# A change to a kernel

A Trainium2 kernel in Tile for eight cores. Each change is traced through the code before it is run; then its result is given, and at the end why.

## The inputs

From the reference program:

~~~python
D_MODEL = 2048
BATCH = 1
SEQ = 512
DEPTH = 1
N_META = 16
EPS = 1e-6
MLA_HEADS = 16
Q_LORA = 512
KV_LORA = 512
QK_NOPE = 128
QK_ROPE = 64
V_HEAD = 128
ROPE_THETA = 10000.0
Q_BLOCK = 128
SSM_WIDTH = 1024
SSM_GROUP = 16
SSM_GROUPS = SSM_WIDTH // SSM_GROUP
SSM_STATE = 64
DT_MIN = 1e-3
DT_MAX = 1e-1
N_BRANCH = 2
D_FF = -(-8 * D_MODEL // (3 * 256)) * 256
OFF_Q = Q_LORA
OFF_KV = OFF_Q + KV_LORA
OFF_KR = OFF_KV + QK_ROPE
OFF_U = OFF_KR + SSM_WIDTH
IN_WIDTH = OFF_U + N_BRANCH * D_MODEL
kernel_name = "hybrid_mla_s5_gated_block"
~~~

The reference program's inputs, by name, type and shape, before any split over the cores:

~~~text
x: bfloat16 [1, 512, 2048]
meta_tokens: bfloat16 [16, 2048]
norm_mix: bfloat16 [1, 2048]
w_in: bfloat16 [1, 2048, 6208]
norm_q: bfloat16 [1, 512]
w_q_up: bfloat16 [1, 512, 3072]
norm_kv: bfloat16 [1, 512]
w_kv_up: bfloat16 [1, 512, 4096]
w_attn_proj: bfloat16 [1, 2048, 2048]
ssm_lambda_re: bfloat16 [1, 64, 64]
ssm_lambda_im: bfloat16 [1, 64, 64]
ssm_log_step: bfloat16 [1, 64]
ssm_b_re: bfloat16 [1, 64, 64, 16]
ssm_b_im: bfloat16 [1, 64, 64, 16]
ssm_c_re: bfloat16 [1, 64, 16, 64]
ssm_c_im: bfloat16 [1, 64, 16, 64]
ssm_d: bfloat16 [1, 64, 16]
w_glu_val: bfloat16 [1, 1024, 2048]
w_glu_gate: bfloat16 [1, 1024, 2048]
w_out: bfloat16 [1, 2048, 2048]
norm_ffn: bfloat16 [1, 2048]
w_ffn_gate: bfloat16 [1, 2048, 5632]
w_ffn_up: bfloat16 [1, 2048, 5632]
w_ffn_down: bfloat16 [1, 5632, 2048]
norm_final: bfloat16 [2048]
~~~

## The kernel

This version passes the check below. Parts that the changes do not touch are left out, as marked.

~~~python
import math
import numpy as np
import concourse.bass as bass
from concourse import mybir
AF = mybir.ActivationFunctionType
ALU = mybir.AluOpType
AX = mybir.AxisListType
BF = mybir.dt.bfloat16
HF = mybir.dt.float16
F32 = mybir.dt.float32
ALL = ("core_a", "core_b", "hbm")
GROUPS = [list(range(8))]
D = 2048
T = 528
NT = 512
NM = 16
EPS = 1e-6
OFF_KR = 1024
OFF_U = 1088
OFF_G = 2112
FF = 704
NC = 132
INV2PI = 0.15915494309189535
TWOPI = 6.283185
MAGIC = 12582912.0
NEG = -1.0e30
def input_shard_spec():
    return {
        "w_q_up": (None, None, ALL),
        "w_kv_up": (None, None, ALL),
        "w_attn_proj": (None, None, ALL),
        "ssm_lambda_re": (None, ALL, None),
        "ssm_lambda_im": (None, ALL, None),
        "ssm_log_step": (None, ALL),
        "ssm_b_re": (None, ALL, None, None),
        "ssm_b_im": (None, ALL, None, None),
        "ssm_c_re": (None, ALL, None, None),
        "ssm_c_im": (None, ALL, None, None),
        "ssm_d": (None, ALL, None),
        "w_glu_val": (None, None, ALL),
        "w_glu_gate": (None, None, ALL),
        "w_out": (None, None, ALL),
        "norm_ffn": (None, ALL),
        "w_ffn_gate": (None, None, ALL),
        "w_ffn_up": (None, None, ALL),
        "w_ffn_down": (None, None, ALL),
        "norm_final": (ALL,),
    }
class Arena:
    def __init__(self, pool, limit):
        self.pool, self.limit, self.used = pool, limit, []
    def __call__(self, name, shape, dtype, life):
        size = int(np.prod(shape[1:])) * mybir.dt.size(dtype)
        size = (size + 31) // 32 * 32
        a, b = life
        busy = sorted((o, o + s) for o, s, x, y in self.used if not (y < a or b < x))
        off = 0
        for lo, hi in busy:
            if off + size <= lo:
                break
            off = max(off, hi)
        assert off + size <= self.limit, f"SBUF full at {name}: {off + size}"
        self.used.append((off, size, a, b))
        return self.pool.tile(shape, dtype, name=name, tag=name, offset=off)
def _host_tables():
    half = 32
    freqs = (10000.0 ** (-np.arange(half, dtype=np.float32) / half)).astype(np.float32)
    ang = np.arange(T, dtype=np.float32)[:, None] * freqs[None, :]
    c, s = np.cos(ang).T, np.sin(ang).T
    cos = np.concatenate([c, c, c, c], 0)
    sin = np.concatenate([-s, s, -s, s], 0)
    return np.concatenate([cos, sin], 1).astype(np.float16)
ORDERED = {mybir.EngineType.PE, mybir.EngineType.DVE, mybir.EngineType.Activation, mybir.EngineType.Pool}
def kernel(tc, ins, outs):
    with tc.manual_schedule(engines=ORDERED):
        _body(tc, ins, outs)
def _body(tc, ins, outs):
    nc = tc.nc
    out = outs[0]
    V, S, G, PE = nc.vector, nc.scalar, nc.gpsimd, nc.tensor
    pid = nc.partition_id()
    streams = [0]
    def gather(dst, src, pattern="R p f -> S p R f"):
        streams[0] += 1
        with tc.collective(replica_groups=GROUPS, shared_outs=[dst], sems=1, stream=f"s{streams[0] % 4}") as cc:
            (recv,) = cc.sems
            inc = cc.remote_dma_broadcast_einops(dst, src, remote_sem=recv, repeat=pattern)
            cc.wait_inc(recv, inc, acquire=[dst])
    def after(dma, inst):
        tc.add_manual_dep(dma.ins, inst.ins.name,
                          mybir.DependencyInfo(mybir.DependencyClass.Sync, mybir.DependencyReason.DATA), reason="order of loads")
    with tc.sbuf_pool(name="sb", bufs=1) as pool, tc.psum_pool(name="pp", bufs=1) as pp:
        al = Arena(pool, 207 * 1024)
        def P1(name="ps", dtype=F32, w=512):
            return pp.tile([128, w], dtype, tag="ps", bufs=4, name=name)
        def P2(name="ps2", dtype=F32, w=1024):
            return pp.tile([128, w], dtype, tag="ps2", bufs=2, name=name)
        gm = al("gm", [24, 128], BF, (0, 0))
        ident = al("ident", [128, 128], BF, (0, 99))
        identf = al("identf", [128, 128], F32, (0, 1))
        V.memset(ident[:], 0.0)
        V.memset(identf[:], 0.0)
        xm = al("xm", [NM, D], BF, (0, 0))
        warm = al("warm", [128, 512], BF, (0, 0))
        G.memset(warm[:], 0.0)
        for t in (ident, identf):
            G.affine_select(out=t[:], in_=t[:], compare_op=ALU.not_equal, fill=1.0, base=0,
                            pattern=[[-1, 128]], channel_multiplier=1)
        ones = al("ones", [128, 128], BF, (0, 99))
        V.memset(ones[:], 1.0)
        cst = al("cst", [128, 4], F32, (0, 99))
        for i, v in enumerate([EPS, -0.5 * math.log(192.0), 0.25 * TWOPI]):
            V.memset(cst[:, i:i + 1], v)
        c_eps, c_sc, c_q = cst[:, 0:1], cst[:, 1:2], cst[:, 2:3]
        w_in = ins["w_in"]
        xq = [al(f"xq{q}", [128, 4, 512], BF, (0, 0)) for q in range(4)]
        wqkv = [al(f"wqkv{q}", [128, 4, 128], BF, (0, 0)) for q in range(4)]
        def load_x(q):
            nc.sync.dma_start(out=xq[q][:], in_=ins["x"][0, :, 512 * q:512 * q + 512].rearrange("(i p) c -> p i c", p=128))
        def load_w(q):
            nc.sync.dma_start(out=wqkv[q][:], in_=w_in[0, 512 * q:512 * q + 512, bass.ds(pid * 128, 128)].rearrange("(k p) c -> p k c", p=128))
        for f, q in ((load_x, 0), (load_w, 0), (load_x, 1), (load_w, 1), (load_x, 2), (load_w, 2), (load_x, 3), (load_w, 3)):
            f(q)
        nc.scalar.dma_start(out=gm[0:16, :], in_=ins["norm_mix"][0, :].rearrange("(k p) -> k p", p=128))
        nc.scalar.dma_start(out=gm[16:20, :], in_=ins["norm_q"][0, :].rearrange("(k p) -> k p", p=128))
        nc.scalar.dma_start(out=gm[20:24, :], in_=ins["norm_kv"][0, :].rearrange("(k p) -> k p", p=128))
        nc.scalar.dma_start(out=xm[0:NM, :], in_=ins["meta_tokens"][:, :])
        ms = al("ms", [128, 256], BF, (0, 0))
        nc.scalar.dma_start(out=ms[:], in_=ins["meta_tokens"][:, :].rearrange("t (s c) -> (t s) c", s=8))
        S.preload_act_table_set("natural_log_exp_and_others")
        ropetab = nc.inline_tensor(_host_tables(), name="ropetab")
        L4 = (0, 4)
        lre = al("lre", [128, 4], BF, L4)
        lim = al("lim", [128, 4], BF, L4)
        lst = al("lst", [128, 4], BF, L4)
        nc.sync.dma_start(out=lre[:], in_=ins["ssm_lambda_re"][0].rearrange("(j g) n -> (g n) j", g=2))
        nc.sync.dma_start(out=lim[:], in_=ins["ssm_lambda_im"][0].rearrange("(j g) n -> (g n) j", g=2))
        for g2 in range(2):
            nc.sync.dma_start(out=lst[64 * g2:64 * g2 + 64, :], in_=ins["ssm_log_step"][0].rearrange("(j g) -> g j", g=2)[g2:g2 + 1].to_broadcast([64, 4]))
        wu = al("wu", [128, 16, 128], BF, (0, 2))
        def load_u(z):
            nc.sync.dma_start(out=wu[:, 8 * z:8 * z + 8], in_=w_in[0, 1024 * z:1024 * z + 1024, bass.ds(pid * 128 + OFF_U, 128)].rearrange("(k p) c -> p k c", p=128))
        wkr = al("wkr", [128, 16, 64], BF, (0, 2))
        nc.sync.dma_start(out=wkr[:], in_=w_in[0, :, OFF_KR:OFF_U].rearrange("(k p) c -> p k c", p=128))
        ropek = al("ropek", [128, 2, 66], HF, (0, 3))
        nc.sync.dma_start(out=ropek[:], in_=ropetab[:].rearrange("p (a t) -> p a t", a=2)[:, :, bass.ds(pid * 66, 66)])
        load_u(0)
        load_u(1)
        wg = al("wg", [128, 2, 16, 256], BF, (0, 4))
        def load_g(b, z):
            return nc.sync.dma_start(out=wg[:, b, 8 * z:8 * z + 8], in_=w_in[0, 1024 * z:1024 * z + 1024, bass.ds(pid * 256 + OFF_G + b * D, 256)].rearrange("(k p) c -> p k c", p=128))
        load_g(0, 0)
        load_g(0, 1)
        wq = al("wq", [128, 4, 384], BF, (0, 3))
        nc.sync.dma_start(out=wq[:], in_=ins["w_q_up"][0].rearrange("(k p) c -> p k c", p=128))
        bre = al("bre", [128, 4, 16], BF, L4)
        bim = al("bim", [128, 4, 16], BF, L4)
        cn = [al(f"cn{i}", [128, 2, 64], BF, L4) for i in range(2)]
        dbf = al("dbf", [128, 4], BF, L4)
        rope = al("rope", [128, 2, NT], HF, (0, 3))
        rope_d = lambda: nc.sync.dma_start(out=rope[:], in_=ropetab[:].rearrange("p (a t) -> p a t", a=2)[:, :, NM:T])
        selm = al("selm", [128, 16], F32, (0, 1))
        V.memset(selm[:], 1.0)
        G.affine_select(out=selm[:], in_=selm[:], compare_op=ALU.is_ge, fill=0.0, base=0, pattern=[[-8, 16]], channel_multiplier=1)
        G.affine_select(out=selm[:], in_=selm[:], compare_op=ALU.is_ge, fill=0.0, base=7, pattern=[[8, 16]], channel_multiplier=-1)
        wps = P1("wps")
        for _ in range(6):
            PE.matmul(wps[:], lhsT=warm[:, 0:128], rhs=warm[:], start=True, stop=True)
        gmf = al("gmf", [128, 24], F32, (0, 4))
        gmb = al("gmb", [128, 16], BF, (0, 2))
        glatf = al("glatf", [128, 1], F32, (0, 1))
        xT = al("xT", [128, 16, T], BF, (0, 2))
        hT = al("hT", [128, 16, T], BF, (1, 4))
        ss = al("ss", [128, 4, 4], F32, (0, 1))
        ssm = al("ssm", [128, 1], F32, (0, 1))
        junk = al("junk", [128, 512], BF, (0, 1))
        junk2 = al("junk2", [128, 512], BF, (0, 1))
        lat_ps = P2("latps")
        wqg = []
        def lat_mm(k):
            for c in range(2):
                PE.matmul(lat_ps[:, 512 * c:512 * c + 264], lhsT=wqg[k // 4][:, k % 4, :], rhs=xT[:, k, 264 * c:264 * c + 264],
                          start=(k == 0), stop=(k == 15))
        def square(q, i):
            S.activation(junk[:], xq[q][:, i, :], AF.Square, accum_out=ss[:, i, q:q + 1])
        mylat = al("mylat", [128, T + 76], HF, (0, 1))
        G.memset(mylat[:, T + 10:T + 76], 0.0)
        identh = al("identh", [128, 128], HF, (0, 3))
        V.tensor_copy(identh[:], ident[:])
        sst = al("sst", [128, 5], F32, (0, 1))
        V.memset(sst[:], 1.0)
        tri = al("tri", [128, 128], BF, (0, 4))
        Wr = al("Wr", [128, 4, 7, 32], BF, L4)
        Wi = al("Wi", [128, 4, 7, 32], BF, L4)
        ctr = al("ctr", [128, 4, 32], BF, L4)
        cti = al("cti", [128, 4, 32], BF, L4)
        qr = al("qr", [128, 2, NT], HF, (0, 4))
        vv = al("vv", [128, 5, 256], BF, (0, 4))
        pw = al("pw", [128, 8], F32, L4)
        cio = al("cio", [128, NC + 4], F32, L4)
        ioi = al("ioi", [128, NC], mybir.dt.int32, L4)
        def two(ap):
            return ap.rearrange("p (c n) -> p c n", c=2)
        def tiny(name, w=4):
            return al(name, [128, w], F32, L4)
        lr, li, st = tiny("lr"), tiny("li"), tiny("st")
        lrs, ph, kk_, tau, tau4 = tiny("lrs"), tiny("ph"), tiny("kk"), tiny("tau"), tiny("tau4")
        tm, lm, mg = tiny("tm", 28), tiny("lm", 28), tiny("mg", 28)
        cs, rn = tiny("cs", 56), tiny("rn", 56)
        rn4 = tiny("rn4")
        rb = al("rb", [128, T], F32, (1, 4))
        latsq = al("latsq", [128, T], BF, (1, 1))
        def v4(ap, b):
            return ap.rearrange("p (j m) -> p j m", j=4)
        def bc(ap, m):
            return ap.unsqueeze(2).to_broadcast([128, 4, m])
        den, t1, t2, nr = tiny("den"), tiny("t1"), tiny("t2"), tiny("nr")
        df = tiny("df")
        def scale_w(q):
            t = al(f"wqg{q}", [128, 4, 128], HF, (0, 0))
            G.tensor_tensor(t[:], wqkv[q][:], gmb[:, 4 * q:4 * q + 4].unsqueeze(2).to_broadcast([128, 4, 128]), ALU.mult)
            wqg.append(t)
        def s5_chain():
            m7 = pw[:, 0:7].unsqueeze(1).to_broadcast([128, 4, 7])
            S.activation(st[:], lst[:], AF.Exp)
            G.tensor_copy(lr[:], lre[:])
            G.tensor_copy(li[:], lim[:])
            G.tensor_tensor(ph[:], li[:], st[:], ALU.mult)
            G.tensor_tensor(lrs[:], lr[:], st[:], ALU.mult)
            G.tensor_scalar(kk_[:], ph[:], INV2PI, MAGIC, ALU.mult, ALU.add)
            G.tensor_tensor(v4(lm[:], 7), bc(lrs[:], 7), m7, ALU.mult)
            G.tensor_scalar(kk_[:], kk_[:], MAGIC, None, ALU.subtract)
            for c in (6.28125, 1.9340515136718750e-03, 1.2556659146887157e-06):
                G.tensor_scalar(t1[:], kk_[:], -c, None, ALU.mult)
                G.tensor_tensor(ph[:], t1[:], ph[:], ALU.add)
            G.tensor_scalar(tau[:], ph[:], INV2PI, None, ALU.mult)
            G.tensor_scalar(tau4[:], tau[:], 4.0, None, ALU.mult)
            G.tensor_tensor(v4(tm[:], 7), bc(tau[:], 7), m7, ALU.mult)
            G.tensor_scalar(rn4[:], tau4[:], MAGIC, None, ALU.add)
            G.tensor_scalar(cs[:, 0:28], tm[:], 0.25, None, ALU.add)
            G.tensor_scalar(rn4[:], rn4[:], MAGIC, None, ALU.subtract)
            G.tensor_copy(cs[:, 28:56], tm[:])
            G.tensor_tensor(tau4[:], tau4[:], rn4[:], ALU.subtract)
            G.tensor_scalar(rn[:], cs[:], MAGIC, None, ALU.add)
            G.tensor_scalar(rn[:], rn[:], MAGIC, None, ALU.subtract)
            G.tensor_tensor(cs[:], cs[:], rn[:], ALU.subtract)
        G.memset(tri[:], 0.0)
        G.affine_select(out=tri[:], in_=tri[:], compare_op=ALU.is_ge, fill=NEG, base=0,
                        pattern=[[-1, 128]], channel_multiplier=1)
        for t in (ctr, cti):
            G.memset(t[:], 0.0)
        G.memset(vv[:, 0, :], 0.0)
        for i, v in enumerate((1, 2, 3, 4, 3, 2, 1)):
            G.memset(pw[:, i:i + 1], float(v))
        G.iota(ioi[:], pattern=[[1, NC]], base=1, channel_multiplier=0)
        G.tensor_copy(cio[:, 0:NC], ioi[:])
        for k in range(16):
            q, kk = divmod(k, 4)
            tp = P1("tp", BF, 1024)
            for i in range(4):
                PE.transpose(tp[:, 128 * i:128 * i + 128], xq[q][:, i, 128 * kk:128 * kk + 128], ident[:])
            if kk == 0:
                for i in range((3, 3, 3, 3)[q]):
                    square(q, i)
                if q == 0:
                    S.activation(junk[:, 0:256], ms[:], AF.Square, accum_out=ssm[:])
            V.tensor_copy(xT[:, k, NM:T], tp[:, 0:NT])
            if k == 1:
                gps_ = P1("gmps", BF, 1024)
                PE.transpose(gps_[:, 0:24], gm[:], ident[0:24, 0:24])
                V.tensor_copy(gmb[:], gps_[:, 0:16])
                V.tensor_copy(gmf[:], gps_[:, 0:24])
                V.tensor_copy(glatf[:], gmf[:, bass.ds(pid + 16, 1)])
            if k == 1:
                tm_ = P1("tpm", BF, 1024)
                for m in range(16):
                    PE.transpose(tm_[:, NM * m:NM * m + NM], xm[:, 128 * m:128 * m + 128], ident[0:NM, 0:NM])
                for _ in range(2):
                    PE.matmul(wps[:], lhsT=warm[:, 0:128], rhs=warm[:], start=True, stop=True)
                V.tensor_copy(xT[:, :, 0:NM], tm_[:, 0:256].rearrange("p (k t) -> p k t", k=16))
            if k in (4, 8, 12):
                scale_w(q)
                if q == 1:
                    G.memset(Wr[:], 0.0)
            if k == 1:
                scale_w(0)
            if k == 13:
                s5_chain()
                G.memset(Wi[:], 0.0)
                G.memset(qr[:], 0.0)
            if kk == 1:
                for i in (3,):
                    V.scalar_tensor_tensor(junk2[:], xq[q][:, i, :], 1.0, xq[q][:, i, :], ALU.mult, ALU.mult, accum_out=ss[:, i, q:q + 1])
            if k == 12:
                psm = P1("psm")
                PE.matmul(psm[0:16, 0:1], lhsT=selm[:], rhs=ssm[:, 0:1], start=True, stop=True)
                V.tensor_copy(sst[0:16, 0:1], psm[0:16, 0:1])
            if k == 13:
                V.tensor_reduce(sst[:, 1:5], ss[:], AX.X, ALU.add)
                lnt = al("lnt", [128, 5], F32, (0, 1))
                rbt = al("rbt", [128, 5], F32, (0, 1))
                rb2t = al("rb2t", [128, 5], F32, (0, 3))
                rbp = al("rbp", [128, 2, 5], BF, (0, 1))
                S.activation(lnt[:], sst[:], AF.Ln, bias=c_eps, scale=1.0 / D)
                S.activation(rbt[:], lnt[:], AF.Exp, scale=-0.5)
                S.activation(rb2t[:], lnt[:], AF.Exp, scale=-1.0)
            for n in (k - 4,):
                if n >= 0:
                    lat_mm(n)
        V.tensor_copy(rbp[:, 0, :], rbt[:])
        V.tensor_tensor(rbp[:, 1, :], rbt[:], rbp[:, 0, :], ALU.subtract)
        lat_mm(12)
        lat_mm(13)
        lat_mm(14)
        lat_mm(15)
        ebm, eb = P1("ebm"), P1("eb")
        for z in range(2):
            PE.matmul(ebm[:, 0:NM], lhsT=rbp[:, z, 0:1].to_broadcast([128, 128]), rhs=ident[:, 0:NM], start=(z == 0), stop=(z == 1))
        for i in range(4):
            for z in range(2):
                PE.matmul(eb[:, 128 * i:128 * i + 128], lhsT=rbp[:, z, i + 1:i + 2].to_broadcast([128, 128]), rhs=ident[:], start=(z == 0), stop=(z == 1))
        latv = two(lat_ps[:])[:, :, 0:264]
        def hT_on(E, k):
            if E is S:
                S.activation(hT[:, k, :], xT[:, k, :], AF.Copy, scale=gmf[:, k:k + 1])
            else:
                V.tensor_scalar(hT[:, k, :], xT[:, k, :], gmf[:, k:k + 1], None, ALU.mult)
        hT_on(S, 3)
        hT_on(S, 4)
        S.activation(rb[:, 0:NM], ebm[:, 0:NM], AF.Copy)
        S.activation(rb[:, NM:264], eb[:, 0:248], AF.Copy)
        S.activation(rb[:, 264:T], eb[:, 248:512], AF.Copy)
        S.activation(two(latsq[:]), latv, AF.Square)
        hT_on(V, 0)
        wkg = al("wkg", [128, 16, 128], HF, (1, 2))
        V.tensor_tensor(wkg[:, :, 0:64], wkr[:], gmb[:].unsqueeze(2).to_broadcast([128, 16, 64]), ALU.mult)
        V.tensor_copy(wkg[:, :, 96:128], wkg[:, :, 0:32])
        V.tensor_copy(wkg[:, :, 64:96], wkg[:, :, 32:64])
        hT_on(V, 1)
        hT_on(V, 2)
        hT_on(V, 5)
        kr_ps = P1("krps")
        u_ps = P2("ups")
        order = [0, 3, 4, 1, 2, 8, 5, 6, 7, 9, 10, 15, 14, 11, 13, 12]
        def u_mm(n):
            k = order[n]
            for c in range(2):
                PE.matmul(u_ps[:, 512 * c:512 * c + 264], lhsT=wu[:, k, :], rhs=hT[:, k, 264 * c:264 * c + 264],
                          start=(n == 0), stop=(n == 15))
        hT_on(S, 8)
        for n in range(3):
            u_mm(n)
        for k in range(16):
            PE.matmul(kr_ps[:, 0:66], lhsT=wkg[:, k, :], rhs=xT[:, k, bass.ds(pid * 66, 66)], start=(k == 0), stop=(k == 15))
            if k == 10:
                u_mm(3)
        ka = al("ka", [64, 66], F32, (1, 3))
        kb = al("kb", [64, 66], F32, (1, 3))
        V.scalar_tensor_tensor(mylat[:, 0:264], lat_ps[:, 0:264], glatf[:, 0:1], rb[:, 0:264], ALU.mult, ALU.mult)
        V.scalar_tensor_tensor(mylat[:, 264:T], lat_ps[:, 512:776], glatf[:, 0:1], rb[:, 264:T], ALU.mult, ALU.mult)
        for k in (6, 7):
            hT_on(V, k)
        V.tensor_tensor(ka[:], kr_ps[0:64, 0:66], ropek[0:64, 0, :], ALU.mult)
        V.tensor_tensor(kb[:], kr_ps[64:128, 0:66], ropek[64:128, 1, :], ALU.mult)
        CH = [(0, 128)] + [(NM + 128 * i, NM + 128 * i + 128) for i in range(4)]
        st_ps = P1("stps")
        for c, (a, b) in enumerate(CH):
            PE.matmul(st_ps[:, c:c + 1], lhsT=latsq[:, a:b], rhs=ones[:, 0:1], start=True, stop=True)
        V.tensor_tensor(ka[:], ka[:], kb[:], ALU.add)
        mst = mylat[:, T:T + 10].bitcast(BF).rearrange("p (c z) -> p c z", z=2)
        V.tensor_copy(mst[:, :, 0], st_ps[:, 0:5])
        V.tensor_tensor(mylat[0:64, T + 10:T + 76], ka[:], rb[0:64, bass.ds(pid * 66, 66)], ALU.mult)
        mylat_i = V.tensor_tensor(mst[:, :, 1], st_ps[:, 0:5], mst[:, :, 0], ALU.subtract)
        lat = al("lat", [128, 8, T + 76], HF, (1, 3))
        gather(lat[:], mylat[:])
        S.activation(mg[:], lm[:], AF.Exp)
        for k in (9, 10, 11, 12):
            hT_on(S, k)
        hT_on(V, 15)
        hT_on(V, 14)
        hT_on(V, 13)
        for n in range(4, 16):
            u_mm(n)
        wqs = al("wqs", [128, 4, 128], BF, (0, 3))
        wqp = al("wqp", [128, 4, 128], BF, (0, 3))
        after(nc.sync.dma_start(out=bre[:], in_=ins["ssm_b_re"][0].rearrange("(j g) n p -> (g n) j p", g=2)), mylat_i)
        after(nc.sync.dma_start(out=bim[:], in_=ins["ssm_b_im"][0].rearrange("(j g) n p -> (g n) j p", g=2)), mylat_i)
        wkv = al("wkv", [128, 4, 512], BF, (1, 3))
        d = nc.sync.dma_start(out=wkv[:], in_=ins["w_kv_up"][0].rearrange("(k p) c -> p k c", p=128))
        after(d, mylat_i)
        for i, n in enumerate(("ssm_c_re", "ssm_c_im")):
            after(nc.sync.dma_start(out=cn[i][:], in_=ins[n][0].rearrange("g p n -> (g p) n").unsqueeze(1).to_broadcast([128, 2, 64])), mylat_i)
        for t in range(4):
            after(nc.sync.dma_start(out=dbf[32 * t:32 * t + 32, :], in_=ins["ssm_d"][0].rearrange("(j g) p -> (g p) j", g=2)), mylat_i)
        after(rope_d(), mylat_i)
        for b, z in ((1, 0), (1, 1)):
            after(load_g(b, z), mylat_i)
        wgu = [al(f"wgu{c}", [128, 4, 2 * FF], BF, ((4, 4, 5, 5)[c], 7)) for c in range(4)]
        def load_ffn(c, dep, parts=(0, 1, 2)):
            t = wgu[c]
            rows = slice(512 * c, 512 * c + 512)
            g_, u_ = ins["w_ffn_gate"][0, rows, :], ins["w_ffn_up"][0, rows, :]
            for n, (o, src) in enumerate(((t[:, :, 0:FF], g_), (t[:, :, FF:FF + 64], u_[:, 640:704]), (t[:, :, FF + 64:2 * FF], u_[:, 0:640]))):
                if n in parts:
                    d = nc.sync.dma_start(out=o, in_=src.rearrange("(k p) c -> p k c", p=128))
                    after(d, dep)
        krope = al("krope", [128, 8, 66], HF, (2, 4))
        krf = krope[:].rearrange("p r t -> p (r t)")
        uT = al("uT", [128, T], BF, (2, 4))
        U = al("U", [128, 4, NC], BF, (2, 4))
        EC = al("EC", [128, 4 * NC], BF, (1, 4))
        ES = al("ES", [128, 4 * NC], BF, (1, 4))
        tha = al("tha", [128, 4 * NC], F32, (1, 4))
        rnc = al("rnc", [128, 4 * NC], F32, (1, 4))
        rns = al("rns", [128, 4 * NC], F32, (1, 4))
        rho = al("rho", [128, 4, NC], F32, (1, 4))
        def s5_tables():
            V.tensor_tensor(v4(tha[:], NC), tau4[:].unsqueeze(2).to_broadcast([128, 4, NC]),
                            cio[:, 0:NC].unsqueeze(1).to_broadcast([128, 4, NC]), ALU.mult)
            for rr, a in ((rnc, 0.25), (rns, 0.0)):
                V.tensor_scalar(rr[:], tha[:], a, MAGIC, ALU.add, ALU.add)
                V.scalar_tensor_tensor(rr[:], rr[:], MAGIC, tha[:], ALU.subtract, ALU.subtract)
            V.tensor_copy(rho[:], v4(mg[:], 7)[:, :, 3:4].to_broadcast([128, 4, NC]))
            V.memset(rho[:, :, 0:1], 0.0)
            V.tensor_tensor(den[:], lr[:], lr[:], ALU.mult)
            V.tensor_tensor(t2[:], li[:], li[:], ALU.mult)
            V.tensor_tensor(den[:], den[:], t2[:], ALU.add)
            V.reciprocal(den[:], den[:])
        def s5_sin():
            S.activation(cs[:], cs[:], AF.Sin, scale=TWOPI)
            S.activation(EC[:], rnc[:], AF.Sin, scale=-TWOPI, bias=c_q)
            S.activation(ES[:], rns[:], AF.Sin, scale=-TWOPI)
            S.preload_act_table_set("natural_log_exp_and_others")
        ar, ai = tiny("ar", 28), tiny("ai", 28)
        cfr, cfi = tiny("cfr"), tiny("cfi")
        bbr, bbi = al("bbr", [128, 4, 16], F32, L4), al("bbi", [128, 4, 16], F32, L4)
        u1, u2 = al("u1", [128, 4, 16], F32, L4), al("u2", [128, 4, 16], F32, L4)
        u3, u4 = al("u3", [128, 4, 16], F32, L4), al("u4", [128, 4, 16], F32, L4)
        x1, x2 = al("x1", [128, 4, 3, 16], F32, (1, 4)), al("x2", [128, 4, 3, 16], F32, (1, 4))
        x3, x4 = al("x3", [128, 4, 3, 16], F32, (1, 4)), al("x4", [128, 4, 3, 16], F32, (1, 4))
        y1, y2 = al("y1", [128, 4, 4, 32], F32, (1, 4)), al("y2", [128, 4, 4, 32], F32, (1, 4))
        y3, y4 = al("y3", [128, 4, 4, 32], F32, (1, 4)), al("y4", [128, 4, 4, 32], F32, (1, 4))
        Vr = al("Vr", [128, 4, 4, 32], BF, (1, 4))
        Vi = al("Vi", [128, 4, 4, 32], BF, (1, 4))
        Mt = al("Mt", [128, 4, 128], BF, (1, 4))
        Wt = al("Wt", [128, 2, 4, 128], BF, (1, 4))
        def s5_b():
            G.tensor_tensor(ar[:], mg[:], cs[:, 0:28], ALU.mult)
            G.tensor_tensor(ai[:], mg[:], cs[:, 28:56], ALU.mult)
            a1r, a1i = v4(ar[:], 7)[:, :, 0], v4(ai[:], 7)[:, :, 0]
            G.tensor_scalar(nr[:], a1r, -1.0, None, ALU.add)
            G.tensor_tensor(t1[:], nr[:], lr[:], ALU.mult)
            G.tensor_tensor(t2[:], a1i, li[:], ALU.mult)
            G.tensor_tensor(cfr[:], t1[:], t2[:], ALU.add)
            G.tensor_tensor(cfr[:], cfr[:], den[:], ALU.mult)
            G.tensor_tensor(t1[:], a1i, lr[:], ALU.mult)
            G.tensor_tensor(t2[:], nr[:], li[:], ALU.mult)
            G.tensor_tensor(cfi[:], t1[:], t2[:], ALU.subtract)
            G.tensor_tensor(cfi[:], cfi[:], den[:], ALU.mult)
            G.tensor_tensor(u1[:], bc(cfr[:], 16), bre[:], ALU.mult)
            G.tensor_tensor(u2[:], bc(cfi[:], 16), bim[:], ALU.mult)
            G.tensor_tensor(u3[:], bc(cfr[:], 16), bim[:], ALU.mult)
            G.tensor_tensor(u4[:], bc(cfi[:], 16), bre[:], ALU.mult)
            G.tensor_tensor(bbr[:], u1[:], u2[:], ALU.subtract)
            G.tensor_tensor(bbi[:], u3[:], u4[:], ALU.add)
            arb = v4(ar[:], 7)[:, :, 4:7].unsqueeze(3).to_broadcast([128, 4, 3, 16])
            aib = v4(ai[:], 7)[:, :, 4:7].unsqueeze(3).to_broadcast([128, 4, 3, 16])
            br3 = bbr[:].unsqueeze(2).to_broadcast([128, 4, 3, 16])
            bi3 = bbi[:].unsqueeze(2).to_broadcast([128, 4, 3, 16])
            G.tensor_tensor(x1[:], arb, br3, ALU.mult)
            G.tensor_tensor(x2[:], aib, bi3, ALU.mult)
            G.tensor_tensor(x3[:], arb, bi3, ALU.mult)
            G.tensor_tensor(x4[:], aib, br3, ALU.mult)
            for g2 in range(2):
                rows, cols = slice(64 * g2, 64 * g2 + 64), slice(16 * g2, 16 * g2 + 16)
                G.tensor_tensor(Wr[rows, :, 0:3, cols], x1[rows], x2[rows], ALU.subtract)
                G.tensor_copy(Wr[rows, :, 3, cols], bbr[rows])
                G.tensor_tensor(Wi[rows, :, 0:3, cols], x3[rows], x4[rows], ALU.add)
                G.tensor_copy(Wi[rows, :, 3, cols], bbi[rows])
        def s5_c():
            arb = v4(ar[:], 7)[:, :, 0:4].unsqueeze(3).to_broadcast([128, 4, 4, 32])
            aib = v4(ai[:], 7)[:, :, 0:4].unsqueeze(3).to_broadcast([128, 4, 4, 32])
            cr4 = ctr[:].unsqueeze(2).to_broadcast([128, 4, 4, 32])
            ci4 = cti[:].unsqueeze(2).to_broadcast([128, 4, 4, 32])
            G.tensor_copy(df[:], dbf[:])
            G.tensor_tensor(y1[:], arb, cr4, ALU.mult)
            G.tensor_tensor(y2[:], aib, ci4, ALU.mult)
            G.tensor_tensor(y3[:], arb, ci4, ALU.mult)
            G.tensor_tensor(y4[:], aib, cr4, ALU.mult)
            G.tensor_tensor(Vr[:], y1[:], y2[:], ALU.add)
            G.tensor_tensor(Vi[:], y3[:], y4[:], ALU.subtract)
        def s5_dd():
            for j in range(4):
                V.tensor_scalar(dd[:, j, :], ident[:], df[:, j:j + 1], None, ALU.mult)
        def s5_ct():
            ctp = P2("ctp", BF, 2048)
            for i in range(2):
                PE.transpose(ctp[:, 1024 * i:1024 * i + 128], cn[i][:].rearrange("p a n -> p (a n)"), ident[:])
            for i, ct in enumerate((ctr, cti)):
                tp = ctp[:, 1024 * i:1024 * i + 128]
                for g2 in range(2):
                    rows = slice(64 * g2, 64 * g2 + 64)
                    S.activation(ct[rows, :, 16 * g2:16 * g2 + 16],
                                 tp[rows, 0:128].rearrange("p (j c) -> p j c", j=4)[:, :, 16 * g2:16 * g2 + 16],
                                 AF.Copy, scale=1.0 if i == 0 else -1.0)
        def s5_wt():
            for i, w in enumerate((Wr, Wi)):
                tp = P1("wtp", BF, 1024)
                for j in range(4):
                    PE.transpose(tp[:, 128 * j:128 * j + 128], w[:, j, 0:4, :].rearrange("p i c -> p (i c)"), ident[:])
                S.activation(Wt[:, i].rearrange("p j c -> p (j c)"), tp[:, 0:512], AF.Copy)
        mpsl = []
        def s5_mt_mm():
            mps = P1("mps")
            mpsl.append(mps)
            PE.matmul(mps[:], lhsT=ident[:], rhs=dd[:].rearrange("p j c -> p (j c)"), start=True, stop=False)
            for j in range(4):
                for t in range(4):
                    o = mps[:, 128 * j + 32 * t:128 * j + 32 * t + 32]
                    PE.matmul(o, lhsT=Wr[:, j, 3 - t:7 - t, :], rhs=ctr[:, j, :], start=False, stop=False)
                    PE.matmul(o, lhsT=Wi[:, j, 3 - t:7 - t, :], rhs=cti[:, j, :], start=False, stop=(j == 3 and t == 3))
        dd = al("dd", [128, 4, 128], BF, (1, 4))
        def s5_mt():
            S.activation(Mt[:].rearrange("p j c -> p (j c)"), mpsl[0][:], AF.Copy)
        LS = (3, 4)
# ... lines 526 to 530 left out
        def s5_inject():
            for i, dst in enumerate((wrb, wib)):
                ps = P2("wps2")
                for j in range(4):
                    o = 512 * (j // 2) + NC * (j % 2)
                    PE.matmul(ps[:, o:o + NC], lhsT=Wt[:, i, j, :], rhs=U[:, j, :], start=True, stop=True)
                S.activation(two(dst[:]), two(ps[:])[:, :, 0:264], AF.Copy)
        def scan_a():
            V.tensor_tensor(sa[:], wrb[:], EC[:], ALU.mult)
            V.tensor_tensor(sb[:], wib[:], ES[:], ALU.mult)
            G.tensor_tensor(sc[:], wib[:], EC[:], ALU.mult)
            G.tensor_tensor(sd[:], wrb[:], ES[:], ALU.mult)
            V.tensor_tensor(wr2[:], sa[:], sb[:], ALU.add)
            G.tensor_tensor(wi2[:], sc[:], sd[:], ALU.subtract)
        def scan_b(i):
            rf_ = rho[:].rearrange("p j c -> p (j c)")
            V.tensor_tensor_scan((wrb, wib)[i][:], rf_, (wr2, wi2)[i][:], 0.0, ALU.mult, ALU.add)
        def scan_c():
            V.tensor_tensor(sa[:], wrb[:], EC[:], ALU.mult)
            V.tensor_tensor(sb[:], wib[:], ES[:], ALU.mult)
            G.tensor_tensor(sc[:], wrb[:], ES[:], ALU.mult)
            G.tensor_tensor(sd[:], wib[:], EC[:], ALU.mult)
            V.tensor_tensor(Xr[:].rearrange("p j c -> p (j c)"), sa[:], sb[:], ALU.subtract)
        def scan_d():
            V.tensor_tensor(Xi[:].rearrange("p j c -> p (j c)"), sc[:], sd[:], ALU.add)
# ... lines 556 to 558 left out
        def s5_y():
            y_ps = P1("yps")
            for j in range(4):
                o = y_ps[:, 128 * j:128 * j + 128]
                PE.matmul(o, lhsT=Mt[:, j, :], rhs=U[:, j, 4:NC], start=True, stop=False)
                PE.matmul(o, lhsT=Vr[:, j].rearrange("p t c -> p (t c)"), rhs=Xr[:, j, 3:NC - 1], start=False, stop=False)
                PE.matmul(o, lhsT=Vi[:, j].rearrange("p t c -> p (t c)"), rhs=Xi[:, j, 3:NC - 1], start=False, stop=True)
            return y_ps
        def s5_out(y_ps):
            S.activation(gy[:], y_ps[:], AF.Gelu_apprx_tanh)
            for j in range(4):
                for t in range(4):
                    E = (G, V, S, V)[t]
                    r = (E.copy if E is S else E.tensor_copy)(yT[32 * j:32 * j + 32, :].rearrange("p (c t) -> p c t", t=4)[:, :, t],
                                      gy[32 * t:32 * t + 32, 128 * j:128 * j + 128])
            gather(yag[:], yT[:])
            return r
# ... lines 576 to 578 left out
        def gate(n, lo=0, hi=8):
            bj, part_ = divmod(n, 2)
            b, j = divmod(bj, 2)
            if part_ == 0 and lo == 0:
                gate_ps[bj] = P1("gps")
            ps = gate_ps[bj]
            for k in range(8 * part_ + lo, 8 * part_ + hi):
                PE.matmul(ps[:], lhsT=wg[:, b, k, 128 * j:128 * j + 128], rhs=hT[:, k, NM:T], start=(k == 0), stop=(k == 15))
        def gate_out(bj):
            gate_n.append(V.tensor_tensor(zg[:, bj, :], gate_ps[bj][:], rb[:, NM:T], ALU.mult))
        rq = al("rq", [128, NT], HF, (3, 3))
        rkv = al("rkv", [128, T], HF, (3, 3))
# ... lines 591 to 593 left out
        SS = al("SS", [128, 2, 5], F32, (3, 3))
# ... lines 595 to 598 left out
        VT = CH
        def up_q(lhs):
            ps = P1("qps")
            for k in range(4):
                PE.matmul(ps[:], lhsT=lhs(k), rhs=lat[:, k, NM:T], start=(k == 0), stop=(k == 3))
            return ps
        def up_k(h):
            ps = P2("kps")
            for k in range(4):
                for c in range(2):
                    PE.matmul(ps[:, 512 * c:512 * c + 264], lhsT=wkv[:, k, 256 * h:256 * h + 128],
                              rhs=lat[:, 4 + k, 264 * c:264 * c + 264], start=(k == 0), stop=(k == 3))
            V.tensor_tensor(two(kn[:, h, :]), two(ps[:])[:, :, 0:264], two(rkv[:]), ALU.mult)
        wv = wkv[:].rearrange("p k (h c) -> p k h c", h=2)
        wide = []
        def up_v(i):
            a, b = VT[i]
            if i == 0:
                wide.append(P2("vps"))
            ps = wide[0][:, 512 * i:512 * i + 512] if i < 2 else P1("vps")
            for k in range(4):
                PE.matmul(ps[:, 0:256], lhsT=lat[:, 4 + k, a:b], rhs=wv[:, k, :, 128:256], start=(k == 0), stop=(k == 3))
            return ps
        def v_out(i, ps):
            n = NM if i == 0 else 128
            S.activation(vv[0:n, i, :], ps[0:n, 0:256], AF.Copy, scale=rv[0:n, i:i + 1])
        s5_tables()
# ... lines 626 to 633 left out
        V.tensor_tensor(SS[:], SS[:], rb2t[:].unsqueeze(1).to_broadcast([128, 2, 5]), ALU.mult)
        V.tensor_tensor(two(uT[:]), two(u_ps[:])[:, :, 0:264], two(rb[:]), ALU.mult)
        s5_b()
        def s5_u(js):
          for j in js:
            for t in range(4):
                (S.copy if t < 3 else G.tensor_copy)(U[32 * t:32 * t + 32, j, :], uT[32 * j:32 * j + 32, :].rearrange("p (c t) -> p c t", t=4)[:, :, t])
# ... lines 641 to 644 left out
        s5_u(range(3))
        qs_ps = P1("qsps")
        for i in range(4):
            PE.matmul(qs_ps[:, 128 * i:128 * i + 128], lhsT=rqt[:, i + 1:i + 2].to_broadcast([128, 128]), rhs=identh[:], start=True, stop=True)
        ks_ps = P2("ksps")
        for i in range(4):
            PE.matmul(ks_ps[:, 128 * i:128 * i + 128], lhsT=rkt[:, i + 1:i + 2].to_broadcast([128, 128]), rhs=identh[:], start=True, stop=True)
        PE.matmul(ks_ps[:, 512:512 + NM], lhsT=rkt[:, 0:1].to_broadcast([128, 128]), rhs=identh[:, 0:NM], start=True, stop=True)
        S.activation(rq[:], qs_ps[:], AF.Copy)
        S.activation(rkv[:, NM:T], ks_ps[:, 0:512], AF.Copy)
        S.activation(rkv[:, 0:NM], ks_ps[:, 512:512 + NM], AF.Copy)
        src5 = wq[:].rearrange("p k (h c) -> p k h c", h=2)
        dst5 = wqs[:].rearrange("p k (h c) -> p k h c", h=2)
# ... lines 658 to 684 left out
        PT = [al(f"PT{h}", [128, 5, NT], BF, (3, 4)) for h in range(2)]
        Pts = {}
        def score(t):
            h, i = divmod(t, 4)
            W = 144 + 128 * i
# ... lines 690 to 692 left out
            for a, b in [(0, min(W, 512)), (512, W)]:
                if a >= b:
                    continue
                PE.matmul(sps[:, a:b], lhsT=qn[:, h, qsl], rhs=kn[:, h, a:b], start=True, stop=False)
                PE.matmul(sps[:, a:b], lhsT=qr[:, h, qsl], rhs=krf[:, a:b], start=False, stop=False)
                m0 = 16 + 128 * i
                x, y = max(a, m0), b
                PE.matmul(sps[:, x:y], lhsT=ident[:], rhs=tri[:, x - m0:y - m0], start=False, stop=True)
            Pt = al(f"P{t}", [128, W], BF, (3, 4))
            mx = al(f"mx{h}{i}", [128, 1], F32, (3, 4))
            V.tensor_reduce(mx[:], sps[:, 0:W], AX.X, ALU.max, negate=True)
            sm = al(f"sm{h}{i}", [128, 1], F32, (3, 4))
            S.activation(Pt[:, 0:W], sps[:, 0:W], AF.Exp, bias=mx[:, 0:1], accum_out=sm[:, 0:1])
            Pts[t] = (Pt, sm, W)
        def norm(t):
            Pt, sm, W = Pts[t]
            V.reciprocal(sm[:], sm[:])
            return V.tensor_scalar(Pt[:, 0:W], Pt[:, 0:W], sm[:, 0:1], None, ALU.mult)
        def trans(t, E="S"):
            h, i = divmod(t, 4)
            nb = i + 2
            tp = P1("ptp", BF, 1024)
            for b in range(nb):
                a, z = CH[b]
                PE.transpose(tp[:, 128 * b:128 * b + 128], Pts[t][0][:, a:z], ident[:])
            dst = PT[h][:, 0:nb, 128 * i:128 * i + 128]
# ... lines 719 to 723 left out
        def pv(h, E="S"):
            ops = P1("ops")
            for b in range(5):
                q0 = 128 * max(b - 1, 0)
                PE.matmul(ops[:, q0:NT], lhsT=vv[:, b, 128 * h:128 * h + 128], rhs=PT[h][:, b, q0:NT], start=(b == 0), stop=(b == 4))
            mine = al(f"attnm{h}", [128, NT], BF, (3, 4))
            r = S.activation(mine[:], ops[:], AF.Copy) if E == "S" else V.tensor_copy(mine[:], ops[:])
            gather(attn[h][:], mine[:])
            return r
# ... lines 733 to 735 left out
        wglu = al("wglu", [128, 2, 8, 256], BF, (1, 5))
        for b, n in enumerate(("w_glu_val", "w_glu_gate")):
            d = nc.sync.dma_start(out=wglu[:, b], in_=ins[n][0].rearrange("(k p) c -> p k c", p=128))
            after(d, mylat_i)
# ... lines 740 to 742 left out
        xo = al("xo", [128, 4, 256], BF, (1, 6))
        d = nc.sync.dma_start(out=xo[:], in_=ins["x"][0, :, bass.ds(pid * 256, 256)].rearrange("(i p) c -> p i c", p=128))
        after(d, mylat_i)
        gffn = al("gffn", [128, 2], BF, (1, 6))
# ... lines 747 to 809 left out
        HT = NT // 2
        def ht(s):
            return slice(HT * s, HT * s + HT)
        def jj(ap):
            return ap.rearrange("p (j t) -> p j t", j=2)
        mix = [[al(f"mix{s}{j}", [128, 8, HT], BF, (5, 6)) for j in range(2)] for s in range(2)]
        def proj(s, js=(0, 1), hs=(0, 1), pss=None):
            pss = pss or {j: P1("aps") for j in js}
            for h in hs:
                for j in js:
                    for r in range(8):
                        PE.matmul(pss[j][:, 0:HT], lhsT=wproj[:, 2 * r + h, 128 * j:128 * j + 128],
                                  rhs=attn[h][:, r, ht(s)], start=(h == 0 and r == 0), stop=(h == 1 and r == 7))
            return pss
        glu_i = []
        def glu(s):
            pss = []
            for b in (1, 0):
                ps = P1(f"glu{b}")
                for j in range(2):
                    for r in range(8):
# ... lines 831 to 840 left out
        def side(s, tg, vps):
            V.tensor_tensor(so[s][:], tg[:], vps[:], ALU.mult)
        def mixout(s, j, aps):
            c = slice(HT * j, HT * j + HT)
            V.tensor_tensor(mm[s][:, c], aps[j][:, 0:HT], tz[:, j, ht(s)], ALU.mult)
            r = V.tensor_tensor(mm[s][:, c], mm[s][:, c], so[s][:, c], ALU.add)
            gather(mix[s][j][:], mm[s][:, c])
            return r
# ... lines 849 to 853 left out
        def oproj(s, between=None):
            ps = P1("hps")
            for j in range(2):
                if j == 1 and between:
# ... lines 858 to 875 left out
        def stats2(s, sq2):
            s2ps = P1("s2ps")
            for j in range(2):
                PE.matmul(s2ps[:, 0:HT], lhsT=ones[:], rhs=sq2[:, j, :], start=(j == 0), stop=(j == 1))
            mp2 = al(f"mp2{s}", [1, 2 * HT], BF, (6, 6))
            V.tensor_copy(mp2[:, 0:HT], s2ps[0:1, 0:HT])
            V.tensor_tensor(mp2[:, HT:2 * HT], s2ps[0:1, 0:HT], mp2[:, 0:HT], ALU.subtract)
            gather(part2[s][:], mp2[:], "R p f -> S (R p) f")
        rff = [al(f"rff{s}", [128, HT], F32, (6, 7)) for s in range(2)]
        def rstd2(s):
            rps = P2("rps")
            for a in range(2):
                PE.matmul(rps[:, 0:HT], lhsT=ones[0:8, :], rhs=part2[s][:, HT * a:HT * a + HT], start=(a == 0), stop=(a == 1))
            S.activation(rff[s][:], rps[:, 0:HT], AF.Ln, bias=c_eps, scale=1.0 / D)
            S.activation(rff[s][:], rff[s][:], AF.Exp, scale=-0.5)
# ... lines 891 to 907 left out
        def ffmm(ps, c, s, width=128):
            for r in range(8):
                for j in range(2):
                    k = 2 * r + j
                    PE.matmul(ps, lhsT=wgu[k // 4][:, k % 4, c:c + 128], rhs=h2ag[s][:, r, j, :], start=(k == 0), stop=(k == 15))
        def ffn_mm(n, s):
            ps = P1("fps")
            if n == 5:
                ffmm(ps[:, 0:HT], 640, s)
            else:
                ffmm(ps[:, 0:HT], 128 * n, s)
                ffmm(ps[:, HT:NT], 768 + 128 * n, s)
            return ps
        SLOT = {0: ("a", 0), 1: ("a", 1), 2: ("b", 0), 3: ("b", 1), 4: ("c", 0)}
# ... lines 922 to 951 left out
        def merge5(s):
            t, m = ffag[(5, s)]
            for two_ in range(2):
                G.tensor_copy(m[64 * two_:64 * two_ + 64], t[:].rearrange("p (r two) t -> p two r t", two=2)[:, two_])
# ... lines 956 to 1002 left out
        def down(i):
            ps = P1("dps")
            o = ps[:, 0:256]
            down_mm(i, o, 0, 256)
# ... lines 1007 to 1016 left out
        def down_split(i, between):
            fs = []
            for h in range(2):
                ps = P1("dps")
                o = ps[:, 0:128]
                down_mm(i, o, 128 * h, 128)
# ... lines 1023 to 1035 left out
        def tail(i, fin):
# ... lines 1037 to 1053 left out
            def scale(E, dst, src):
                if E is S:
                    S.activation(dst, src, AF.Copy, scale=rs[:, 0:1])
                else:
                    E.tensor_scalar(dst, src, rs[:, 0:1], None, ALU.mult)
            for a, b, E in ((0, 3, V), (6, 8, S), (3, 6, V)):
# ... lines 1060 to 1064 left out
                Q = nc.scalar if split and E is S else nc.sync
# ... lines 1066 to 1076 left out
~~~

## The check

Each version is built for the chip and then run in the instruction-level simulator with its race detector on. The run must end, and the outputs must be finite and agree with the reference within bounds. A version can fail by a data race, a semaphore race, a deadlock, NaN or inf, wrong values, a read of memory that it has not written, or a refusal by the build. The simulator fills memory that was never written with NaN and refuses most reads of bytes that still belong to an earlier tile. Tile gives a tile its slot at its first write; tiles of one tag take their slots in the order in which the code first writes them, while other ready work may be reordered; a deadlock over slots is found when the kernel is built. The race detector takes semaphore waits and drains, with what follows from them, as order. Queue order serves between TensorE's matmuls and transposes, except in the row-tile case below; on another engine it does not order a compute instruction's write after an earlier compute instruction's read, whatever the distance. It also counts as data races, when nothing orders them, two engines on one PSUM bank and 32-partition quadrant, reads included; two matmuls from different row tiles of one tiling mode into one bank and quadrant; and two Pool instructions in which different Q7 cores both read or both write the same 16 partitions, the cores being counted from each operand's start partition. A wait on an engine's compute instruction covers its earlier compute instructions. Most reads of SBUF or PSUM bytes last written under another tensor's name are refused, padding included.

## Change 1, to the kernel above

~~~diff
--- before.py
+++ after.py
@@ -140,11 +140,11 @@
         wu = al("wu", [128, 16, 128], BF, (0, 2))
         def load_u(z):
             nc.sync.dma_start(out=wu[:, 8 * z:8 * z + 8], in_=w_in[0, 1024 * z:1024 * z + 1024, bass.ds(pid * 128 + OFF_U, 128)].rearrange("(k p) c -> p k c", p=128))
+        load_u(0)
         wkr = al("wkr", [128, 16, 64], BF, (0, 2))
         nc.sync.dma_start(out=wkr[:], in_=w_in[0, :, OFF_KR:OFF_U].rearrange("(k p) c -> p k c", p=128))
         ropek = al("ropek", [128, 2, 66], HF, (0, 3))
         nc.sync.dma_start(out=ropek[:], in_=ropetab[:].rearrange("p (a t) -> p a t", a=2)[:, :, bass.ds(pid * 66, 66)])
-        load_u(0)
         load_u(1)
         wg = al("wg", [128, 2, 16, 256], BF, (0, 4))
         def load_g(b, z):
@@ -332,40 +332,39 @@
         S.activation(rb[:, 264:T], eb[:, 248:512], AF.Copy)
         S.activation(two(latsq[:]), latv, AF.Square)
         hT_on(V, 0)
+        hT_on(V, 1)
+        hT_on(V, 2)
         wkg = al("wkg", [128, 16, 128], HF, (1, 2))
         V.tensor_tensor(wkg[:, :, 0:64], wkr[:], gmb[:].unsqueeze(2).to_broadcast([128, 16, 64]), ALU.mult)
         V.tensor_copy(wkg[:, :, 96:128], wkg[:, :, 0:32])
         V.tensor_copy(wkg[:, :, 64:96], wkg[:, :, 32:64])
-        hT_on(V, 1)
-        hT_on(V, 2)
-        hT_on(V, 5)
         kr_ps = P1("krps")
         u_ps = P2("ups")
-        order = [0, 3, 4, 1, 2, 8, 5, 6, 7, 9, 10, 15, 14, 11, 13, 12]
+        order = [0, 1, 3, 2, 4, 8, 5, 6, 7, 15, 9, 14, 10, 11, 13, 12]
         def u_mm(n):
             k = order[n]
             for c in range(2):
                 PE.matmul(u_ps[:, 512 * c:512 * c + 264], lhsT=wu[:, k, :], rhs=hT[:, k, 264 * c:264 * c + 264],
                           start=(n == 0), stop=(n == 15))
         hT_on(S, 8)
-        for n in range(3):
+        for n in range(5):
             u_mm(n)
-        for k in range(16):
-            PE.matmul(kr_ps[:, 0:66], lhsT=wkg[:, k, :], rhs=xT[:, k, bass.ds(pid * 66, 66)], start=(k == 0), stop=(k == 15))
-            if k == 10:
-                u_mm(3)
-        ka = al("ka", [64, 66], F32, (1, 3))
-        kb = al("kb", [64, 66], F32, (1, 3))
-        V.scalar_tensor_tensor(mylat[:, 0:264], lat_ps[:, 0:264], glatf[:, 0:1], rb[:, 0:264], ALU.mult, ALU.mult)
-        V.scalar_tensor_tensor(mylat[:, 264:T], lat_ps[:, 512:776], glatf[:, 0:1], rb[:, 264:T], ALU.mult, ALU.mult)
-        for k in (6, 7):
-            hT_on(V, k)
-        V.tensor_tensor(ka[:], kr_ps[0:64, 0:66], ropek[0:64, 0, :], ALU.mult)
-        V.tensor_tensor(kb[:], kr_ps[64:128, 0:66], ropek[64:128, 1, :], ALU.mult)
         CH = [(0, 128)] + [(NM + 128 * i, NM + 128 * i + 128) for i in range(4)]
         st_ps = P1("stps")
         for c, (a, b) in enumerate(CH):
             PE.matmul(st_ps[:, c:c + 1], lhsT=latsq[:, a:b], rhs=ones[:, 0:1], start=True, stop=True)
+        for k in range(16):
+            PE.matmul(kr_ps[:, 0:66], lhsT=wkg[:, k, :], rhs=xT[:, k, bass.ds(pid * 66, 66)], start=(k == 0), stop=(k == 15))
+            if k in (3, 6, 9, 12):
+                u_mm(5 + (k - 3) // 3)
+        ka = al("ka", [64, 66], F32, (1, 3))
+        kb = al("kb", [64, 66], F32, (1, 3))
+        for k in (5, 6, 7, 15, 14):
+            hT_on(V, k)
+        V.scalar_tensor_tensor(mylat[:, 0:264], lat_ps[:, 0:264], glatf[:, 0:1], rb[:, 0:264], ALU.mult, ALU.mult)
+        V.scalar_tensor_tensor(mylat[:, 264:T], lat_ps[:, 512:776], glatf[:, 0:1], rb[:, 264:T], ALU.mult, ALU.mult)
+        V.tensor_tensor(ka[:], kr_ps[0:64, 0:66], ropek[0:64, 0, :], ALU.mult)
+        V.tensor_tensor(kb[:], kr_ps[64:128, 0:66], ropek[64:128, 1, :], ALU.mult)
         V.tensor_tensor(ka[:], ka[:], kb[:], ALU.add)
         mst = mylat[:, T:T + 10].bitcast(BF).rearrange("p (c z) -> p c z", z=2)
         V.tensor_copy(mst[:, :, 0], st_ps[:, 0:5])
@@ -376,10 +375,8 @@
         S.activation(mg[:], lm[:], AF.Exp)
         for k in (9, 10, 11, 12):
             hT_on(S, k)
-        hT_on(V, 15)
-        hT_on(V, 14)
         hT_on(V, 13)
-        for n in range(4, 16):
+        for n in range(9, 16):
             u_mm(n)
         wqs = al("wqs", [128, 4, 128], BF, (0, 3))
         wqp = al("wqp", [128, 4, 128], BF, (0, 3))
~~~

### Trace

1. The diff, hunk by hunk.
   - Hunk 1: `load_u(0)` moves ahead of the `wkr` and `ropek` loads on `nc.sync`. It touches `wu[:, 0:8]`; `load_u(1)` stays after `ropek`.
   - Hunk 2a: `hT_on(V, 1)` and `hT_on(V, 2)` move ahead of the `wkg` build. `hT_on(V, 5)` leaves that place.
   - Hunk 2b: `order` becomes `[0, 1, 3, 2, 4, 8, 5, 6, 7, 15, 9, 14, 10, 11, 13, 12]`, and the first `u_mm` loop runs 5 trips, not 3.
   - Hunk 2c: the `st_ps` matmuls (tag `ps`) move ahead of the `kr_ps` loop.
   - Hunk 2d: inside the `kr_ps` loop, `u_mm(5 + (k - 3) // 3)` runs at k = 3, 6, 9, 12, in place of `u_mm(3)` at k = 10.
   - Hunk 2e: `hT_on(V, k)` for 5, 6, 7, 15, 14 stands after the `kr_ps` loop, before the two `mylat` products. `ka`, `kb` keep their tiles.
   - Hunk 3: `hT_on(V, 15)` and `hT_on(V, 14)` go from their old place, and the last `u_mm` loop runs over 9..15.

2. Hunk 1. `wu[:, 0:8]` is written by the moved DMA and read first in `u_mm(0)`, far later. `wu` is an arena tile defined before it. The arena calls for `wu`, `wkr` and `ropek` keep their order, so every offset is unchanged. Tile attaches the DMA completion wait to the reader. Only the time of arrival changes.

3. Count of the `u_ps` accumulation. Calls are n = 0..4, then n = 5, 6, 7, 8 from k = 3, 6, 9, 12 (5 + 0, 5 + 1, 5 + 2, 5 + 3), then 9..15. That is 16 calls, each n once. `start` comes at n = 0 and `stop` at n = 15. The new `order` holds each of 0..15 once. The sum is complete as a count.

4. Tag `ps`, 4 slots. First writes near here run: the last `tp` (k = 15), `ebm`, `eb`, then `st_ps`, then `kr_ps`; the last two have swapped. `st_ps` takes the slot of an older tile whose readers come before. `kr_ps` takes the one behind the last `tp`, or an equally old one, whose only reader is `V.tensor_copy(xT[:, 15, NM:T], ...)`. No slot waits on something queued behind it. `u_ps` and `lat_ps` hold the two `ps2` slots, as declared. The `st_ps` matmuls read `latsq`, written by `S.activation(two(latsq[:]), latv, AF.Square)` earlier in the program, and `ones`. That closes.

5. Accumulation beside accumulation: `u_ps` and `kr_ps` interleave on TensorE. They are different live tiles; PSUM tiles are padded to whole banks, so `start` of `kr_ps` at k = 0 clears only its own bank. The Trainium skill's PSUM page says a `first_mm` matmul clears bits in the bank holding its output, so the open `u_ps` sums keep theirs.

6. Who writes each `hT` chunk before each `u_mm` reads it? The kernel runs under `tc.manual_schedule(engines=ORDERED)` with PE, DVE, Activation and Pool in the set, and dependencies come from the traced access history, so a read depends on writes traced ahead of it. Writes traced before the first `u_mm`: `hT_on(S, 3)`, `hT_on(S, 4)`, `hT_on(V, 0)`, `hT_on(V, 1)`, `hT_on(V, 2)`, `hT_on(S, 8)`. The set is {0, 1, 2, 3, 4, 8}.
   - n = 0..4 read k = 0, 1, 3, 2, 4: all in the set.
   - n = 5, at loop k = 3, reads `order[5]` = 8: in the set.
   - n = 6, at loop k = 6, reads `order[6]` = 5.
   - n = 7, at loop k = 9, reads `order[7]` = 6.
   - n = 8, at loop k = 12, reads `order[8]` = 7.

7. Is chunk 5 written anywhere ahead of loop k = 6? The old `hT_on(V, 5)` was removed from the spot after `wkg`. Its only remaining writer is `for k in (5, 6, 7, 15, 14): hT_on(V, k)`, which stands after the whole `for k in range(16)` loop. Chunks 6 and 7 have the same writer. So `u_mm(6)`, `u_mm(7)` and `u_mm(8)` are traced before the writes. Tile sees a read followed by a write and orders the DVE write after the matmul; it cannot order the matmul after the write.

8. Is it a deadlock instead? DVE's `hT_on(V, 5)` waits for the matmuls of `u_mm(6)`; those wait for no later write of chunk 5. `kr_ps` needs `wkg` and `xT`, both traced earlier. There is no cycle, so the matmul runs with whatever those bytes hold. A race is not the finding either: the later write waits for the read.

9. What do those bytes hold? Arena offsets in order: `gm` 0, `ident` 256, `identf` 512, `xm` 1024, `warm` 5120, `ones` 6144, `cst` 6400 to 6432, `xq0` 6432, `xq1` 10528, `xq2` 14624, `xq3` 18720, `wqkv` 22816 to 26912, `ms` to 27424, then `lre` from 27424. `hT` has life (1, 4) and size 16·528·2 = 16896. For it the (0, 0) tiles do not count as busy, and the gap 6432 to 27424 is 20992 bytes, so `hT` sits at 6432 to 23328. Earlier gaps are too small: 1024 to 6144 is 5120.
   Chunk 5 is 6432 + 5·1056 = 11712 to 12768, inside `xq1` (10528 to 14624). Chunk 6 also lies in `xq1`, chunk 7 in `xq1` and `xq2`. These bytes were last written by the `x` loads under the names `xq1` and `xq2`. The first writes of `hT` give the tile its slot but do not fill chunk 5.

10. Does any other instruction write there as `hT` first? There is no memset of `hT`, and every other write is a single-chunk `hT_on`. Nothing else fills chunks 5, 6 or 7. `u_mm(6)` therefore reads bytes that belong last to `xq1`. The simulator refuses such a read.

11. Remaining places. The last loop reads k = 15, 9, 14, 10, 11, 13, 12: 15 and 14 are written in the new DVE loop, 9..12 on ScalarE and 13 on DVE, all traced before `for n in range(9, 16)`. That closes. The `mylat` products read `lat_ps`, `glatf` and `rb`, all written earlier; only their place on DVE moved. `ka` and `kb` read `kr_ps` after its `stop`. In the old code `u_mm(4)` onward came after the writes of 5, 6 and 7, so this fault is new.

12. Weighing. The read of `hT[:, 5, :]` ahead of its write is certain on every schedule, because Tile orders the DVE write after the matmul. It is met at loop k = 6 of the `kr_ps` loop, before anything downstream could compare values or show a NaN. The alternatives are weaker: wrong values would follow only if the stale `x` bytes were let through, and those bytes hold no NaN, since `xq1` was loaded there. The forecast is a refused read of another tile's bytes.

Verdict before the run: it reads memory that it has not written, or goes out of bounds (chance of passing: 2 in 100).

### Result

The version read memory that it had not written, or went out of bounds.

~~~text
concourse.bass_interp.WorkerFailure: Worker process crashed during simulation: 1 (exit code 1), 2 (exit code 1), 3 (exit code 1), 4 (exit code 1), 5 (exit code 1), 6 (exit code 1), 7 (exit code 1), 8 (exit code 1)
Worker 1 raised RuntimeError: Attempt to read data for sbuf tensor hT_192 (id: 41) accessed memory that's potentially conflicting with
- xq1_130 (line 64, id: 14)
(The other workers' errors are in this exception's `raised`, and on stderr.)
~~~

## Trying a fix

Steps 7 and 9 found it: `hT_192` is `hT`, first read unwritten at chunk 5 in `u_mm(6)`, and `xq1_130` is `xq1`, whose bytes chunk 5 still covers. Chunks 5, 6 and 7 must be written in the traced program before the `kr_ps` loop.

~~~diff
--- before.py
+++ after.py
@@ -348,4 +348,6 @@
                           start=(n == 0), stop=(n == 15))
         hT_on(S, 8)
+        for k in (5, 6, 7, 15, 14):
+            hT_on(V, k)
         for n in range(5):
             u_mm(n)
@@ -360,6 +362,4 @@
         ka = al("ka", [64, 66], F32, (1, 3))
         kb = al("kb", [64, 66], F32, (1, 3))
-        for k in (5, 6, 7, 15, 14):
-            hT_on(V, k)
         V.scalar_tensor_tensor(mylat[:, 0:264], lat_ps[:, 0:264], glatf[:, 0:1], rb[:, 0:264], ALU.mult, ALU.mult)
         V.scalar_tensor_tensor(mylat[:, 264:T], lat_ps[:, 512:776], glatf[:, 0:1], rb[:, 264:T], ALU.mult, ALU.mult)
~~~

The five writes read only `xT` and `gmf`, so they wait for no later matmul. No other DVE instruction stands between the old and new place, so that queue keeps its order. Offsets, slots and the 16 `u_mm` calls stay. Every chunk is now written before its read. What remains is a fault hidden by the refusal, for instance from the swap of `st_ps` and `kr_ps`; that seems unlikely. Chance of passing: 92 in 100.

The patched version passed the check.

The run confirms that writing chunks 5, 6 and 7 earlier ends the refusal; the patched version was not run on a chip. The patch cures the fault and gives up no part of the change, since DVE keeps its queue order. The cause's "must be written in the traced program before the `kr_ps` loop" is too strict: inside the loop, each write ahead of its own `u_mm` would do. No run tested a hunk alone.

## Why change 1 failed

Tile builds dependencies from the accesses in code order, so, of the writes to its bytes, a read waits only for those that stand ahead of it. The refusal is a rule of the stated check: most reads of bytes last written under another tensor's name are refused, this matmul's among them. Before the change, `hT_on(V, 5)` and the writes of 6 and 7 all stood ahead of `for n in range(4, 16)`, which read those chunks.

A chip would be harmed by the code's own order: those matmuls would add leftover `x` data into `u_ps`, giving wrong values (not run).

The trace in hindsight. No wrong step decided the case. Steps 6 and 7 decided it, and they hold. Step 9's offsets recount correctly.

The patched version keeps the early `load_u(0)`, `st_ps` ahead of `kr_ps`, the new `order` and the `u_mm` calls inside the `kr_ps` loop. Its pass bears out the conclusions of steps 2 to 5 for the simulator, with those hunks taken together. Step 4 left open which slot `kr_ps` takes ("or an equally old one"), and no message settles that. The trace named no second fault, and none showed.

To carry over. When a change pulls matmuls of an accumulation earlier or reorders their index list, list for each trip which chunk it reads and find that chunk's write earlier in the code. Tile orders a write placed after the read behind it, so the read gets old bytes.
